# A change to a kernel

A Trainium2 kernel in raw Bass. Each change is traced through the code before it is run; then its result is given, and at the end why.

## The inputs

From the reference program:

~~~python
D_MODEL = 1024
BATCH = 1
SEQ = 1024
DEPTH = 2
N_MIXERS = 2
N_LRU_LAYERS = (DEPTH + N_MIXERS - 1) // N_MIXERS
N_RWKV_LAYERS = DEPTH // N_MIXERS
D_RNN = 1280
LRU_BLOCKS = 10
LRU_BLOCK = D_RNN // LRU_BLOCKS
CONV_WIDTH = 4
LRU_C = 8.0
LRU_MIN_RAD = 0.9
LRU_MAX_RAD = 0.999
RW_HEAD = 64
RW_HEADS = D_MODEL // RW_HEAD
LORA_DECAY = 64
LORA_AAA = 64
LORA_MV = 32
LORA_GATE = 160
N_SHIFT_MIX = 6
RW_GN_EPS = 64e-5
D_FF = ((8 * D_MODEL // 3 + 255) // 256) * 256
D_PLE = 256
RMS_EPS = 1e-6
_first_inputs = first_inputs
_narrow_inputs = first_inputs
DEPTH_2 = 1
CONV_WIDTH_2 = D_MODEL
CONV_SIZE = 31
SSM_WIDTH = D_MODEL // 2
SSM_GROUP = 16
SSM_GROUPS = SSM_WIDTH // SSM_GROUP
SSM_STATE = 64
DT_MIN = 0.001
DT_MAX = 0.1
LN_EPS = 1e-5
IN_SPLITS = (2 * CONV_WIDTH_2, CONV_WIDTH_2, SSM_WIDTH, SSM_WIDTH, D_MODEL, D_MODEL)
IN_WIDTH = sum(IN_SPLITS)
IN_OFFSETS = [int(v) for v in np.cumsum(IN_SPLITS)[:-1]]
_drawn_inputs = setup_inputs
def setup_inputs(seed=0):
    out = dict(first_inputs(seed))
    for name, value in second_inputs(seed + 1).items():
        if name != "x":
            out[name + "_2"] = value
    return out
def setup_inputs(seed=0):
    import zlib
    import numpy as np
    out = dict(_drawn_inputs(seed))
    spreads = {}
    factors = {'conv_b_2': 5.302,
     'conv_ln_gain_2': 3.648,
     'conv_ln_bias_2': 8.0,
     'ssm_lambda_re_2': 64.0,
     'ssm_lambda_im_2': 40.872,
     'ssm_log_dt_2': 44.208,
     'ssm_b_re_2': 57.296,
     'ssm_b_im_2': 58.672,
     'ssm_c_re_2': 58.928,
     'ssm_c_im_2': 56.64,
     'b_ssm_glu_2': 61.1,
     'post_norm_gain_2': 3.592}
    for name, (base, spread) in spreads.items():
        noise = np.random.default_rng([zlib.crc32(name.encode()), seed]).standard_normal(out[name].shape)
        drawn = base * np.exp(spread * noise) if base else spread * noise
        out[name] = jnp.asarray(drawn.astype(out[name].dtype))
    for name, factor in factors.items():
        out[name] = (out[name] * factor).astype(out[name].dtype)
    return out
~~~

## The kernel

This version passes the check below. Parts that the changes do not touch are left out, as marked.

~~~python
import numpy as np
import concourse.bass as bass
from concourse import mybir
from contextlib import ExitStack
P = 128
T = 1024
HALF = 512
D = 1024
DT = D // P
RNN = 1280
RT = RNN // P
FF = 2816
# ... lines 13 to 21 left out
CHUNK = 64
HEAD = 64
# ... lines 24 to 48 left out
    def at(self, n):
        return self.base + n
# ... lines 51 to 59 left out
def build(nc, A, out, stop=None, start=None):
# ... lines 61 to 64 left out
    with ctx:
# ... lines 66 to 93 left out
            def at(self, name, shape, dt, kib):
                return nc.alloc_sbuf_tensor_at(name, shape, dt, offset=self.base + int(kib * 1024))
# ... lines 96 to 119 left out
        pc = sb("rw_pc", [P, DT, T // CHUNK])
# ... lines 121 to 126 left out
        def after(name, n):
            s = sig(name)
            return s.sem, s.at(n)
        def tick(name, by=1):
            return sig(name).sem, by
# ... lines 132 to 145 left out
        class Flow:
# ... lines 147 to 193 left out
            def hi(self, act, upto):
                while self.next_hi <= min(upto, len(self.strips) - 1):
# ... lines 196 to 201 left out
                    act.activation(self.slot(whi, n), self.raw[n], ACT.Copy).then_inc(*tick("w_hi"))
# ... lines 203 to 213 left out
            def half(self, turn, h):
                return ps[self.bank_of[turn]][:, h, :]
# ... lines 216 to 219 left out
            def out(self, turn):
                return tick(f"ps_out_{self.bank_of[turn]}")
# ... lines 222 to 407 left out
        class FastOperand:
# ... lines 409 to 427 left out
            def high(self, act, i, j):
                act.wait_ge(*{0: after("n_raw", j + 1), 1: after("n_raw", 2 * j + 5), 4: after("n_raw", 2 * j + 6),
                              2: after("n_t", j + 1), 3: after("n_t", 2 * j + 6)}[i])
                act.activation(self.hx[i][:, j, :], self.lr[i][:, j, :], ACT.Copy).then_inc(*tick("n_hi"))
            def high_whole(self, act, i):
                act.wait_ge(*after("n_t", 16 if i == 6 else 20))
                act.activation(self.hx[i][:, :, :], self.lr[i][:, :, :], ACT.Copy).then_inc(*tick("n_hi"))
# ... lines 435 to 500 left out
        class LateOperand(FastOperand):
# ... lines 502 to 507 left out
            def high(self, act, i, j):
                act.wait_ge(*{0: after("n_raw", j + 1), 1: after("n_raw", j + 5), 2: after("n_t", j + 1)}[i])
                act.activation(self.hx[i][:, j, :], self.lr[i][:, j, :], ACT.Copy).then_inc(*tick("n_hi"))
            def high_whole(self, act, i):
                act.wait_ge(*(after("n_raw", 12) if i == 4 else after("n_t", {5: 8, 3: 12, 6: 16}[i])))
                act.activation(self.hx[i][:, :, :], self.lr[i][:, :, :], ACT.Copy).then_inc(*tick("n_hi"))
# ... lines 514 to 548 left out
        class FastFeed:
# ... lines 550 to 585 left out
            def emit(self, block, tail, ahead=3):
                W, X, Z, fast, lr = self.W, self.X, self.Z, self.fast, self.lr
# ... lines 588 to 590 left out
                e, s, hx, lx, units = fast.e, fast.s, fast.hx, fast.lx, fast.units
# ... lines 592 to 652 left out
                def _(act):
# ... lines 654 to 665 left out
                    def high(v, i):
                        act.wait_ge(*after(f"x7_in_{i}", 16 * v))
                        act.activation(part(hx, v, i), part(lr, v, i), ACT.Copy).then_inc(*tick("x7_hi"))
                    X.kept_first(act)
                    for q in range(count):
# ... lines 671 to 710 left out
                        if last:
                            act.wait_ge(*after("q_efree", count - inner))
                            Z.high(act, 4)
                            Z.high(act, 5)
# ... lines 715 to 720 left out
                    Z.high(act, 6)
                    Z.high(act, 7)
                    for m in range(2, DT):
                        Z.square(act, m)
                    act.wait_ge(*after("p_in", 16))
                    act.activation(ph, p, ACT.Copy).then_inc(*tick("p_hi"))
                    W.hi(act, at_proj[1])
                    Z.scalar_norm(act)
# ... lines 729 to 743 left out
                def _(dve):
                    def wide(h):
                        return X.rms[:, h * HALF:(h + 1) * HALF].unsqueeze(1).to_broadcast([P, 2, HALF])
# ... lines 747 to 804 left out
                    def low(v, i):
                        dve.wait_ge(*after("x7_hi", 7 * (v - 1) + i + 1))
                        dve.tensor_tensor(part(lx, v, i), part(lr, v, i), part(hx, v, i).bitcast(fp32), ALU.subtract)\
                           .then_inc(*tick("x7_lo"))
                    X.late(dve, fast)
                    for q in range(count):
# ... lines 811 to 826 left out
                        if not more:
                            dve.wait_ge(*after("w_mm", units[q][2] + 1))
                            Z.low(dve, 0)
                            Z.low(dve, 1)
                            Z.sum(dve, 1)
# ... lines 832 to 844 left out
                        if not more:
                            Z.low(dve, 2)
                            Z.low(dve, 3)
# ... lines 848 to 855 left out
                    for m in range(4, DT):
                        Z.low(dve, m)
                    for m in range(2, DT):
                        Z.sum(dve, m)
                    Z.vector_norm(dve)
                    for m in range(DT):
# ... lines 862 to 866 left out
                        Z.scaled(dve, t, at_gate[m]).then_inc(*W.out(W.turn_of[at_gate[m]]))
# ... lines 868 to 919 left out
        PAIRS = T // (2 * CHUNK)
        QD = dram("rw_arbkv", [PAIRS, P, DT, 5, 2 * CHUNK])
        def by_pair(m, j):
            return QD[:, :, m, j, :].rearrange("c p t -> p c t")
        def in_pairs(x):
            return x.rearrange("p (c t) -> p c t", t=2 * CHUNK)
# ... lines 926 to 933 left out
        class SsmPrepare:
            def __init__(self, W, over_h, at, va, cq, spare):
# ... lines 936 to 947 left out
                self.v = {n: over_h(f"sp_{n}", [P, SQ], fp32, 6 + 16 * f * k) for k, n in enumerate(
# ... lines 949 to 996 left out
            def states_out_of(self, act, c):
# ... lines 998 to 1001 left out
                act.activation(self.two[:, :, :].rearrange("p z n -> p (z n)"), W.flat(turn), ACT.Copy).then_inc(*W.out(turn))
# ... lines 1003 to 1020 left out
            def on_vector(self, dve):
# ... lines 1022 to 1072 left out
                def inputs():
                    def wideh(t):
                        return t.unsqueeze(2).to_broadcast([P, SQ, SSM_H])
# ... lines 1076 to 1098 left out
                def states_in(c):
# ... lines 1100 to 1104 left out
                    pr, pi = (pv[:, z, at, :].unsqueeze(3).to_broadcast(dims) for z in range(2))
                    br, bi = (bb[:, z, at, :].unsqueeze(2).to_broadcast(dims) for z in range(2))
                    cmul(self.va[:, 0, :, :, :], self.va[:, 1, :, :, :], pr, pi, br, bi, t, t)
                    dve.engine_nop().then_inc(*tick("sp_va"))
                def states_out(c):
# ... lines 1110 to 1115 left out
                    pr, pi = (pw[:, z, at, :].unsqueeze(3).to_broadcast(dims) for z in range(2))
                    cr, ci = (bc[:, 2 + z, at, :].unsqueeze(2).to_broadcast(dims) for z in range(2))
# ... lines 1118 to 1123 left out
                def feed(c):
# ... lines 1125 to 1127 left out
                    mul(self.dg[:, :, :], const[0:SSM_H, 0, 0:SSM_H].unsqueeze(1).to_broadcast(dims),
                        self.dd[:, 8 * c:8 * c + 8].unsqueeze(2).to_broadcast(dims))
# ... lines 1130 to 1138 left out
                def turn_table():
                    ch(dve.memset(rot[:, 0, :, 0:1], 1.0))
                    ch(dve.memset(rot[:, 1, :, 0:1], 0.0))
                    for i in range(7):
                        m = 1 << i
                        r = self.tmp[:, 0:SQ * m].rearrange("p (q c) -> p q c", q=SQ)
                        wr, wi = (rp[:, 3 + i, z, :].unsqueeze(2).to_broadcast([P, SQ, m]) for z in range(2))
# ... lines 1146 to 1175 left out
        GATE_AT = (0, 1, 2, 3) + tuple(4 + j for j in GATE_OVER)
        KEPT = [f"op_out_{n}_{z}" for n in ("rr", "ks", "aa", "ab", "vv") for z in range(2)]
        KEPT += ["scan_in_a", "scan_in_b", "sc_const"]
        for name in KEPT:
            sig(name)
# ... lines 1181 to 1187 stand in the diff
                self.level = at("sc_level", [P, 5, CHUNK], fp32, 184.75)
                self.first = at("sc_first", [P, CHUNK], fp32, 96.5)
                self.eye = at("sc_eye", [P, CHUNK], fp32, 97)
# ... lines 1191 to 1201 stand in the diff
            MU = {"r": 0, "w": 1, "k": 2, "v": 3, "a": 4, "g": 5}
            def __init__(self, W, xh, xl, tail, pre, stage, early, late, prepare, last_rv, scan):
                self.W, self.xh, self.xl, self.tail, self.pre, self.stage, self.prepare = W, xh, xl, tail, pre, stage, prepare
                self.last_rv, self.scan = last_rv, scan
                tail.next = self
# ... lines 1207 to 1257 left out
            def part(self, pe, n, turn, tiles, xs, signal):
                self.W.enter(pe, turn)
                for i, (j, (h_, l_)) in enumerate(zip(tiles, xs)):
# ... lines 1261 to 1265 left out
            def side(self, pe, m):
# ... lines 1267 to 1272 left out
                for wp, xp in ((whi, xh), (whi, xl), (wlo, xh)):
                    for h in range(2):
                        for j, t in enumerate(turns):
                            rows = slice(j * HEAD, (j + 1) * HEAD)
# ... lines 1277 to 1281 left out
            def gate_part(self, pe, n, turn, i, signal):
# ... lines 1283 to 1286 left out
                for k, (w, x) in enumerate(products):
# ... lines 1288 to 1292 left out
            def scaled(self, dve, j, moved):
# ... lines 1294 to 1296 left out
                groups = (("w", slice(0, HEAD)), ("a", slice(HEAD, P))) if j == 0 else (("g", slice(0, P)),)
                for i, (name, cols) in enumerate(groups):
                    width = cols.stop - cols.start
                    s = self.mu(name) if moved else self.mu1[:, self.MU[name] * DT:(self.MU[name] + 1) * DT]
                    op = dve.tensor_tensor(w[:, :, cols], w[:, :, cols], s.unsqueeze(2).to_broadcast([P, DT, width]), ALU.mult)
# ... lines 1302 to 1323 left out
            def emit(self, block, last_read):
# ... lines 1325 to 1332 left out
                def by_chunk(x):
                    return x.rearrange("p (c t) -> p c t", t=CHUNK)
# ... lines 1335 to 1356 left out
                def _(sp):
# ... lines 1358 to 1375 left out
                    def store(m):
# ... lines 1377 to 1379 left out
                        for i, (name, j) in enumerate((("ks", 0), ("aa", 2), ("rr", 1), ("ab", 3))):
                            sp.wait_ge(*after("op_q", 4 * m + i + 1))
                            if m == DT - 2:
                                sp.dma_start(scan.ops[:, m, j, :], L[name](z)[:, 0:2 * CHUNK])\
                                  .then_inc(*tick("op_out_rr_0" if name == "rr" else "scan_in_b", 16))
# ... lines 1385 to 1389 left out
                    def store_first_pair(m):
                        for i, (name, j) in enumerate((("ks", 0), ("aa", 2), ("rr", 1), ("ab", 3))):
                            sp.wait_ge(*after("op_q", 4 * m + i + 1))
                            src = r_tile(m) if name == "rr" else L[name](m % 2)
                            sp.dma_start(scan.ops[:, m, j, :], src[:, 0:2 * CHUNK]).then_inc(*tick("scan_in_b", 16))
                    def scan_first():
# ... lines 1396 to 1403 left out
                        for k, name in ((0, "scan_in_a"), (4, "scan_in_b")):
# ... lines 1405 to 1407 left out
                        sp.dma_start(scan.ops[:, DT - 2:DT, 4, :], QD[0, :, DT - 2:DT, 4, :]).then_inc(*tick("scan_in_b", 16))
# ... lines 1409 to 1485 left out
                def _(act):
                    def x_high(z, k, src):
                        act.wait_ge(*x_free(z, k))
                        act.activation(xh[:, k, :], src, ACT.Copy).then_inc(*tick("tm_hi"))
# ... lines 1490 to 1508 left out
                    def hidden(j):
                        p = pre[j % 2]
                        act.wait_ge(*after("lora_pre", j + 1))
                        if j == 0:
                            act.activation(p[0:HEAD, :], p[0:HEAD, :], ACT.Tanh).then_inc(*tick("lora_act"))
# ... lines 1514 to 1516 left out
                        act.activation(hid[j][0], p, ACT.Copy).then_inc(*tick("lora_hi"))
                    def put(key, turn, dst):
# ... lines 1519 to 1522 left out
                        act.activation(stage[j % 3], W.flat(turn), ACT.Copy).then_inc(*W.out(turn))
                        act.wait_ge(*W.freed(turn))
                        act.dma_start(dst, in_pairs(stage[j % 3])).then_inc(*tick(f"tm_out_{j % 3}", 16))
                    def put_gate(j):
# ... lines 1527 to 1530 left out
                        act.activation(gates_kept[j], W.flat(turn), ACT.Copy).then_inc(*W.out(turn))
                    def key_out(m):
# ... lines 1533 to 1540 left out
                        act.activation(L["ks"](z), W.flat(turn), ACT.Copy).then_inc(*W.out(turn))
# ... lines 1542 to 1558 left out
                    def powers(m):
# ... lines 1560 to 1567 left out
                        act.activation(pex[:, z, :, 1:1 + CHUNK], by_chunk(L["ss"](z)), ACT.Exp, scale=-DECAY).then_inc(*tick("op_p"))
                        act.wait_ge(*after("op_p", m + 1))
                        act.activation(L["ss"](z), L["ss"](z), ACT.Exp, scale=DECAY).then_inc(*tick("op_pi"))
                        for e in range(2):
                            act.activation(pc[(1 - e) * HEAD:(2 - e) * HEAD, m, :], pex[e * HEAD:(e + 1) * HEAD, z, :, CHUNK], ACT.Copy)\
# ... lines 1573 to 1641 left out
                def _(dve):
# ... lines 1643 to 1703 left out
                    def finish_keys(m):
# ... lines 1705 to 1712 left out
                        dve.scalar_tensor_tensor(out=by_chunk(ks), in0=by_chunk(kk), scalar=-1.0, in1=pex[:, z, :, 0:CHUNK],
                                                 op0=ALU.mult, op1=ALU.mult).then_inc(*tick("op_q"))
                    def finish_rest(m):
# ... lines 1716 to 1722 left out
                        dve.tensor_tensor(by_chunk(rr), by_chunk(rr), pex[:, z, :, 1:1 + CHUNK], ALU.mult).then_inc(*tick("op_q"))
# ... lines 1724 to 1757 left out
                    dve.memset(reset[:, 0:T:CHUNK], 0.0).then_inc(*tick("op_consts"))
# ... lines 1759 to 1793 left out
        def first_layer():
            PART = (5, 5)
            with ExitStack() as c:
# ... lines 1797 to 1815 left out
                fh = [at(f"fast0_xh{i}", [P, 4, HALF], r32, k) for i, k in enumerate(places)]
                fl = [at(f"fast0_xl{i}", [P, 4, HALF], r32, k + 8) for i, k in enumerate(places)]
                fr = [at(f"fast0_xr{i}", [P, 4, HALF], fp32, k + 8) for i, k in enumerate(places)]
# ... lines 1819 to 1836 left out
                pex = at("op_p", [P, 2, T // CHUNK, 1 + CHUNK], fp32, 136)
                ks, sw, ss, aa = (at(f"op_{n}", [P, 2, T], fp32, 144.25 + 8 * k) for k, n in enumerate(("k", "w", "s", "a")))
# ... lines 1839 to 1843 left out
                X = Operand(W, 0, "norm_mix0", xh, xl, rms[:, 0, :], rms[:, 1, :])
                Y = FastOperand(W, "norm_ffn0", fh, fl, fr, ftmp[:, :], rms[:, 0, :], rms[:, 1, :])
                Z = Operand(W, 1, "norm_ple0", zh, zl, rms[:, 0, :], up[:, :], gate[:, :], rms[:, 1, :])
# ... lines 1847 to 1860 left out
                F = FastFeed(W, 0, fast, Y, Z, fr, (p[:, :, :], ph[:, :, :], pl_[:, :, :], gate[:, :], up[:, :], fg))
# ... lines 1862 to 1876 left out
                with nc.Block() as block:
                    @block.sync
                    def _(sp):
# ... lines 1880 to 1888 left out
                        for n in range(RT):
                            if n >= 2:
                                sp.wait_ge(*after("lru_mm", n - 1))
                            for j, name in enumerate(("gate_a", "gate_x")):
# ... lines 1893 to 1900 left out
                    def _(pe):
                        def lru_gates(n):
                            pe.wait_ge(*after(f"gw_in_{n % 2}", 32 * (n // 2 + 1)))
                            pe.wait_ge(*after("conv", 4 * n + 4))
                            for j, t in enumerate(gate_turns[n]):
# ... lines 1906 to 1941 left out
                    def _(act):
# ... lines 1943 to 1955 left out
                        def y_high(n):
# ... lines 1957 to 1959 left out
                            act.activation(ys[n][0], raw_y[n], ACT.Copy).then_inc(*tick("y_hi"))
# ... lines 1961 to 1993 left out
                        for m, s in enumerate(at_out[0]):
# ... lines 1995 to 1997 left out
                        for m, s in enumerate(at_out[1]):
# ... lines 1999 to 2014 left out
                    def _(pl):
# ... lines 2016 to 2028 left out
                        for m, s in enumerate(at_out[0]):
# ... lines 2030 to 2032 left out
                        for m, s in enumerate(at_out[1]):
# ... lines 2034 to 2040 left out
                    def _(dve):
# ... lines 2042 to 2046 left out
                        for n, v in enumerate((RMS_EPS, GN_EPS, LN_EPS, 0.0, RMS_EPS * RMS_EPS)):
# ... lines 2048 to 2084 left out
                        def conv(n):
                            if n > 0:
                                dve.wait_ge(*after("conv", 4 * n))
                            dve.tensor_copy(rec[:, 0:3], col(9, n).to_broadcast([P, 3])).then_inc(*tick("rec_lead"))
# ... lines 2089 to 2141 left out
                        for m, s in enumerate(at_out[0]):
                            add(0, m, s)
                        for m, s in enumerate(at_out[1]):
# ... lines 2145 to 2168 left out
                W.passed()
                operands_passed(2)
        @stage
        def rwkv_scan(QD, pc, o, room):
            NC = T // CHUNK
# ... lines 2174 to 2180 stand in the diff
                                                           room.S, room.grown)
            bank = [ps[b // 2][:, b % 2, :] for b in range(8)]
            eight = [b.rearrange("p (m t) -> p m t", m=DT) for b in bank]
            four = [b.rearrange("p (m t) -> p m t", m=4) for b in bank]
            paired = [b.rearrange("p (e g t) -> p e g t", e=2, g=4) for b in bank]
# ... lines 2186 to 2189 left out
            def half(e):
                return slice(e * HEAD, (e + 1) * HEAD)
            def by_m(t):
                return t.unsqueeze(1).to_broadcast([P, DT, CHUNK])
            def part(t, l, b):
                return t.rearrange("p m (g b c) -> p (m g) b c", b=2, c=2 << l)[:, :, b, :]
            def part_of_tile(t, l, b):
                return t.rearrange("p (g b c) -> p g b c", b=2, c=2 << l)[:, :, b, :]
            def part_of_two(t, l):
                return t.rearrange("p e (g b c) -> p e g b c", b=2, c=2 << l)[:, :, :, 0, :]
# ... lines 2200 to 2208 left out
            for n in PERIODS:
                for j in range(5):
                    if step(n, j) is not None:
                        order[step(n, j)] = len(order)
                        if STEPS[j][1] < LEVELS - 1:
# ... lines 2214 to 2232 left out
            for n in PERIODS:
                if chunk(n - 3) and n - 3 < NC - 1:
                    claim(("S", n - 3))
                if chunk(n + 1):
                    claim_score(n + 1)
                if chunk(n - 2):
                    claim(("Z", n - 2))
                if turned_in(n, 2):
                    claim_time(*turned_in(n, 2))
                if chunk(n - 2):
                    claim(("U", n - 2), 2)
# ... lines 2244 to 2246 left out
            def place(key):
                return 4 + turn[key] % RING
# ... lines 2249 to 2254 left out
            def out(key):
                return tick(f"ring_{turn[key] % RING}")
# ... lines 2257 to 2259 left out
            with nc.Block() as block:
                @block.sync
                def _(sp):
# ... lines 2263 to 2265 left out
                    def load_a(n):
                        sp.wait_ge(*after("sc_raw", 2 * n + 2))
                        sp.wait_ge(*after("sc_first", 2 * n + 2))
                        for e in range(2):
                            sp.dma_start(G[half(1 - e), n % 4, e, :, 0:CHUNK], QD[n // 2, half(e), :, AT, (n % 2) * CHUNK:(n % 2 + 1) * CHUNK])\
# ... lines 2271 to 2290 left out
                def _(pe):
                    def score(n):
                        x = ops[:, :, :, (n % 2) * CHUNK:(n % 2 + 1) * CHUNK]
                        for h in range(2):
                            if n < 2:
                                pe.wait_ge(*(after("scan_in_a", 16) if h == 0 else after("scan_in_b", 144)))
# ... lines 2297 to 2303 left out
                            for m in range(4 * h, 4 * h + 4):
                                for z, src in enumerate((BT, KT)):
                                    for e in range(2):
                                        r = half(1 - e if z == 0 else e)
                                        mm = pe.matmul(four[place(("score", n, h, e))][r, m - 4 * h, :].rearrange("p (j t) -> p j t", j=2),
# ... lines 2309 to 2311 left out
                    def in_time(p, name):
# ... lines 2313 to 2317 left out
                        for m in range(DT):
                            for e in range(2):
                                mm = pe.transpose(eight[place(("time", p, name, e))][:, m, :],
                                                  ops[half(e), m, TURNED[name], :], seye[half(e), :])
                        mm.then_inc(*tick("pe_time"))
                    def grow(w):
# ... lines 2324 to 2329 left out
                        pe.wait_ge(*after("sc_NT", iw + 1))
                        for m in range(DT):
                            mw = pe.matmul(part_of_two(paired[iw % 2][half(m % 2), :, m // 2, :], lw), NT[:, iw % NTS, m, :],
                                           part_of_two(XT[:, cw % TURNS, :, m, :], lw), start=True, stop=True)
                        mw.then_inc(*tick("pe_W"))
                    def spread(x):
                        cx, lx = x
                        ix = order[x]
                        pe.wait_ge(*after("sc_W", 4 * ix + 4))
# ... lines 2339 to 2347 stand in the diff
                            grow(w)
                        if x is not None:
                            spread(x)
                    def zed(n):
                        pe.wait_ge(*gone(("score", n, 1, 1)))
# ... lines 2353 to 2355 left out
                        enter(pe, ("Z", n))
                        for m in range(DT):
                            for e in range(2):
                                mm = pe.matmul(eight[place(("Z", n))][half(e), m, :], G[:, n % 4, e, m, 0:CHUNK], UV[:, n % 4, e, m, :],
                                               start=True, stop=True)
                        mm.then_inc(*tick("pe_Z"))
                    def u_step(n):
                        pe.wait_ge(*after("sc_XX", order[n, LEVELS - 1] + 1))
                        pe.wait_ge(*gone(("Z", n)))
# ... lines 2365 to 2371 stand in the diff
                        pe.wait_ge(*gone(("U", n)))
                        pe.wait_ge(*gone(("time", n // 2, "B", 1)))
                        enter(pe, ("S", n))
                        for m in range(DT):
                            for e in range(2):
                                mm = pe.matmul(eight[place(("S", n))][half(1 - e), m, :], BK[:, n % 4, e, m, :], UV[:, n % 4, e, m, :],
                                               start=True, stop=True)
                        mm.then_inc(*tick("pe_S"))
                    def out_of_state(n):
# ... lines 2381 to 2384 left out
                        for m in range(DT):
                            for e in range(2):
                                mm = pe.matmul(eight[place(("y", n))][half(e), m, :], UV[half(1 - e), n % 4, e, m, :],
                                               rt[half(1 - e), m, a * CHUNK:(a + 1) * CHUNK],
                                               start=(m == 0), stop=False, skip_group_check=True)
                        mm.then_inc(*tick("pe_ys"))
                    def out_of_scores(n):
                        pe.wait_ge(*gone(("U", n)))
                        for m in range(DT):
                            for e in range(2):
                                mm = pe.matmul(eight[place(("y", n))][half(e), m, :], UV[:, n % 4, e, m, :],
                                               G[:, n % 4, e, m, CHUNK:2 * CHUNK], start=False, stop=(m == DT - 1), skip_group_check=True)
# ... lines 2397 to 2422 left out
                def _(act):
                    def w_out(w):
                        if w is None:
                            return
                        c, l = w
                        i = order[w]
                        act.wait_ge(*after("pe_W", i + 1))
                        if c == 0:
# ... lines 2431 to 2437 stand in the diff
                        if n == 2:
                            act.wait_ge(*after("op_out_aa_0", 0))
                        if n >= 4:
                            act.wait_ge(*after("sc_NT", order[n - 4, LEVELS - 1] + 1))
                        for e in range(2):
                            act.activation(Gx[n % 4][half(1 - e), :, :], G[half(1 - e), n % 4, e, :, 0:CHUNK], ACT.Copy).then_inc(*tick("sc_raw"))
                    def time_out(p, name, e, a):
                        dst = UV if name == "V" else BK
                        act.wait_ge(*after("pe_time", 3 * p + 1 + ("K", "B", "V").index(name)))
                        if p >= 2:
                            act.wait_ge(*(after("pe_y", 2 * p - 2) if name == "V" else after("pe_S", 2 * p - 3 + a)))
                        act.activation(dst[half(1 - e if name == "B" else e), (2 * p + a) % 4, e, :, :],
                                       eight[place(("time", p, name, e))][half(a), :, :], ACT.Copy).then_inc(*out(("time", p, name, e)))
                    def z_out(n):
# ... lines 2452 to 2458 stand in the diff
                           .then_inc(*out(("U", n)))
                    def y_out(n):
                        act.wait_ge(*after("pe_y", n + 1))
                        act.activation(o[:, :, n * CHUNK:(n + 1) * CHUNK], eight[place(("y", n))], ACT.Copy).then_inc(*out(("y", n)))
                    to_gx(0)
# ... lines 2464 to 2491 left out
                        if chunk(n - 2):
                            u_out(n - 2)
                        if not even and turned_in(n, 4):
                            for e in range(2):
                                time_out(*turned_in(n, 4), e, 0)
                @block.gpsimd
# ... lines 2498 to 2511 stand in the diff
                            if e == 1:
                                pl.wait_ge(*after("sc_first", 2 * n + 1))
                            pl.tensor_tensor(XX[half(e), n % 4, :, :], G[half(1 - e), n % 4, e, :, 0:CHUNK], by_m(sfirst[:, :])[half(1 - e), :, :],
                                             ALU.mult).then_inc(*tick("sc_first"))
                        pl.wait_ge(*after("sc_first", 2 * n + 2))
                        pl.tensor_tensor(x, x, by_m(seye[:, :]), ALU.add).then_inc(*tick("sc_eye_added"))
                    def level(w):
# ... lines 2519 to 2522 left out
                        pl.wait_ge(*after("sc_raw", 2 * n + 2))
                        if i >= NTS:
                            pl.wait_ge(*after("pe_W", i - NTS + 1))
                        pl.tensor_tensor(NT[:, i % NTS, :, :], Gx[n % 4], by_m(slevel[:, l, :]), ALU.mult)\
# ... lines 2527 to 2543 stand in the diff
                        if chunk(n + 1):
                            begin(n + 1)
                @block.vector
                def _(dve):
                    def score_out(n):
# ... lines 2549 to 2551 left out
                        for h in range(2):
# ... lines 2553 to 2555 left out
                            for e in range(2):
                                dve.tensor_tensor(G[:, n % 4, e, 4 * h:4 * h + 4, :], four[place(("score", n, h, e))],
                                                  smask[:, :, :].rearrange("p a t -> p (a t)").unsqueeze(1).to_broadcast([P, 4, P]),
                                                  ALU.mult).then_inc(*out(("score", n, h, e)))
                    def turn_over(n, name):
                        for e in range(2):
                            dve.transpose(XT[half(1 - e), n % TURNS, e, :, :].rearrange("p m t -> p (m t)"),
                                          XX[half(e), n % 4, :, :].rearrange("p m t -> p (m t)")).then_inc(*tick(name))
                    def turned(n):
                        dve.wait_ge(*after("sc_eye_added", n + 1))
                        if n >= TURNS:
                            dve.wait_ge(*after("pe_W", order[n - TURNS, LEVELS - 1] + 1))
                        turn_over(n, "sc_turned")
                    def x_out(x):
# ... lines 2570 to 2576 left out
                        mine = part(XX[:, n % 4, :, :], l, 1)
                        dve.tensor_tensor(mine, part(eight[2 + k % 2], l, 1), mine, ALU.add).then_inc(*tick("sc_XX"))
                        if l < LEVELS - 1:
                            dve.wait_ge(*after("sc_XX", k + 1))
                            turn_over(n, "sc_XT")
                    def u_out(n):
                        dve.wait_ge(*after("pe_U", n + 1))
                        dve.tensor_copy(UV[half(0), n % 4, 1, :, :], eight[place(("U", n))][half(0), :, :]).then_inc(*out(("U", n)))
                    def state_out(n):
# ... lines 2586 to 2599 stand in the diff
                    dve.wait_ge(*after("sc_clear", 1))
                    dve.wait_ge(*after("sc_const", 64))
                    score_out(0)
                    turned(0)
                    for n in PERIODS:
                        x_out(before(n, 0))
                        if chunk(n - 3) and n - 3 < NC - 1:
                            state_out(n - 3)
                        x_out(before(n, 1))
                        if chunk(n + 1):
                            score_out(n + 1)
                        x_out(before(n, 2))
                        x_out(before(n, 3))
                        if chunk(n + 1):
# ... lines 2614 to 2617 left out
            passed({"sc_const": 64, "scan_in_a": 16, "scan_in_b": 144})
            passed({f"at_in_{k}": 32 * ((NC - k + 3) // 4) for k in range(4)})
            passed({"rt_in": 32 * PAIRS, "sc_SU": 2 * NC, "pe_score": 2 * NC, "pe_time": 3 * PAIRS, "sc_raw": 2 * NC, "sc_first": 2 * NC, "sc_turned": 2 * NC,
                    "sc_XT": 2 * len(turned_order), "sc_zero": LEVELS})
            passed({n: 16 * (PAIRS - 1) for n in ("ops_in_ar", "ops_in_bk", "ops_in_v")})
            passed({f"ring_{b}": sum(incs[b::RING]) for b in range(RING)})
            passed({n: len(order) for n in ("pe_W", "pe_XX", "sc_NT", "sc_XX")})
            passed({"sc_W": 4 * len(order), "sc_clear": 1})
            passed({n: NC for n in ("sc_eye_added", "pe_Z", "pe_U", "pe_ys", "pe_y", "sc_S")})
            passed({"pe_S": NC - 1})
        class TimeMixOut:
# ... lines 2629 to 2636 left out
            def emit(self, block, Y, fast):
# ... lines 2638 to 2696 left out
                def _(act):
# ... lines 2698 to 2702 left out
                    def roots(q):
                        for k in (2 * q, 2 * q + 1):
# ... lines 2705 to 2707 left out
                            act.activation(self.rs[k % 4], W.flat(self.vars[k]), ACT.Ln, scale=1.0 / HEAD, bias=eps[:, 1:2])\
# ... lines 2709 to 2712 left out
                    def high(k):
                        act.wait_ge(*after("ro_gated", k + 1))
                        act.activation(self.hi[:, k, :], o[:, k, :], ACT.Copy).then_inc(*tick("ro_hi"))
# ... lines 2716 to 2736 left out
                    for m, n in enumerate(at):
# ... lines 2738 to 2749 left out
                def _(pl):
                    for m, n in enumerate(at):
# ... lines 2752 to 2758 left out
                def _(dve):
                    def centre(k):
                        dve.wait_ge(*after("ro_sum", k + 1))
                        dve.scalar_tensor_tensor(out=o[:, k, :], in0=W.flat(self.sums[k]), scalar=-1.0 / HEAD, in1=o[:, k, :],
# ... lines 2763 to 2786 left out
                    for m, n in enumerate(at):
# ... lines 2788 to 2857 left out
        class HybridIn:
            LEAD = TAPS - 1
            AT_ONCE = 7
            def __init__(self, W, xh, xl, tail, room):
# ... lines 2862 to 2873 left out
                for j, (kind, i) in enumerate(self.order):
# ... lines 2875 to 2881 left out
            def emit(self, block, last_read):
# ... lines 2883 to 2889 left out
                func = {"zc": ACT.Silu, "u": ACT.Copy, "zs": ACT.Silu, "gc": ACT.Sigmoid, "gs": ACT.Sigmoid}
# ... lines 2891 to 2943 left out
                def _(act):
# ... lines 2945 to 2952 left out
                    for m in range(DT):
                        act.wait_ge(*after("x12", m + 1))
                        act.activation(xh[:, m, :], tmp[m % 2], ACT.Copy).then_inc(*tick("x12_hi"))
# ... lines 2956 to 3089 left out
        def second_layer():
            with ExitStack() as c:
# ... lines 3092 to 3124 left out
                X = LateOperand(W, "norm_ffn1", fh, fl, fr, None, rms[:, 0, :], rms[:, 1, :])
                Z = Operand(W, 0, "norm_ple1", zh, zl, rms[:, 0, :], up[:, :], gate[:, :], rms[:, 1, :])
# ... lines 3127 to 3148 left out
        def hybrid():
            with ExitStack() as c:
# ... lines 3151 to 3174 left out
                with nc.Block() as block:
# ... lines 3176 to 3254 left out
                    def _(act):
# ... lines 3256 to 3263 left out
                        def y_high(m):
                            act.wait_ge(*after("glu_z", m + 1))
                            act.wait_ge(*after("w_mm", at_glu[-1] + 1))
                            act.activation(yh[:, m, :], y[:, m, :], ACT.Copy).then_inc(*tick("y_hi"))
                        def c_high(k):
                            act.wait_ge(*after("ln_y", k + 1))
                            act.activation(ch[:, k, :], H[:, k, :], ACT.Copy).then_inc(*tick("c_hi"))
# ... lines 3271 to 3287 left out
                        for m in range(DT):
                            W.hi(act, at_so[m] + 2)
                            act.wait_ge(*after("co_added", m + 1))
                            act.activation(mh[:, m, :], H[:, m, :], ACT.Copy).then_inc(*tick("m_hi"))
# ... lines 3292 to 3390 left out
        class SsmTail:
# ... lines 3392 to 3400 left out
            def high(self, act, m, y):
                act.wait_ge(*after("sy_t", m + 1))
                act.activation(self.yh[:, m, :], y[:, m, :], ACT.Copy).then_inc(*tick("y_hi"))
# ... lines 3404 to 3409 left out
        def ssm(block, at, early, y, tail):
# ... lines 3411 to 3437 left out
            def _(pe):
# ... lines 3439 to 3463 left out
                def place(k, g):
                    return ps[3 - k % 2][:, g % 2, (g // 2) * P:(g // 2 + 1) * P]
# ... lines 3466 to 3519 left out
            def _(act):
                def turned(k):
                    act.wait_ge(*after("pe_ut", k + 1))
                    act.activation(ut[:, 8 * k:8 * k + 8, :].rearrange("p g c -> p (g c)"), flat[1], ACT.Copy).then_inc(*tick("su_t"))
                def states(k):
# ... lines 3525 to 3527 left out
                    act.activation(b[:, k % 2, :, :, :].rearrange("p z q c -> p (z q c)"), flat[2], ACT.Copy).then_inc(*tick("sb_b"))
                def chunks(k):
# ... lines 3530 to 3532 left out
                    act.activation(uc[:, k % 2, :, :, :].rearrange("p g j h -> p j g h"),
                                   flat[0].rearrange("p (j g h) -> p j g h", j=SC, g=8), ACT.Copy).then_inc(*tick("su_c"))
# ... lines 3535 to 3690 left out
~~~

## The check

Each version is built for the chip and then run in the instruction-level simulator with its race detector on. The run must end, and the outputs must be finite and agree with the reference within bounds. A version can fail by a data race, a semaphore race, a deadlock, NaN or inf, wrong values, a read of memory that it has not written, or a refusal by the build. The simulator fills memory that was never written with NaN and refuses most reads of bytes that still belong to an earlier tile.

## Change 1, to the kernel above

~~~diff
--- before.py
+++ after.py
@@ -1181,7 +1181,7 @@
         class ScanRoom:
             def __init__(self, at):
                 self.G = at("sc_G", [P, 4, 2, DT, P], fp32, 32)
-                self.Z = at("sc_Z", [P, 2, DT, HEAD], fp32, 64)
+                self.Z = at("sc_Z", [P, DT, HEAD], fp32, 64)
                 self.ops = at("sc_ops", [P, DT, 5, 2 * CHUNK], fp32, 72)
                 self.rt = at("sc_rt", [P, DT, 2 * CHUNK], fp32, 92)
                 self.mask = at("sc_mask", [P, 2, CHUNK], fp32, 96)
@@ -1191,11 +1191,11 @@
                 self.UV = at("sc_UV", [P, 4, 2, DT, HEAD], fp32, 97.25)
                 self.XX = at("sc_XX", [P, 4, DT, CHUNK], fp32, 113.25)
                 self.XT = at("sc_XT", [P, 3, 2, DT, CHUNK], fp32, 121.25)
-                self.NT = at("sc_NT", [P, 5, DT, CHUNK], fp32, 133.25)
-                self.Wt = [at(f"sc_Wt{l}", [P, DT, CHUNK], fp32, k) for l, k in enumerate((144.25, 146.25, 150.25, 68, 70))]
-                self.grown = at("sc_grown", [P, DT, HEAD], fp32, 148.25)
+                self.NT = at("sc_NT", [P, 4, DT, CHUNK], fp32, 133.25)
+                self.Wt = [at(f"sc_Wt{l}", [P, DT, 2, CHUNK], fp32, k) for l, k in enumerate((144.25, 172.25, 148.25, 176.25, 68))]
+                self.grown = at("sc_grown", [P, DT, HEAD], fp32, 141.25)
                 self.BK = at("sc_BK", [P, 4, 2, DT, HEAD], fp32, 152.25)
-                self.S = at("sc_S", [P, 2, DT, HEAD], fp32, 176.25)
+                self.S = at("sc_S", [P, DT, HEAD], fp32, 66)
                 early, late = at("sc_Gx", [P, 2, DT, CHUNK], fp32, 180.25), at("sc_Gy", [P, 2, DT, CHUNK], fp32, 168.25)
                 self.Gx = [early[:, 0, :, :], early[:, 1, :, :], late[:, 0, :, :], late[:, 1, :, :]]
         class TimeMixIn:
@@ -2174,7 +2174,7 @@
             PAIRS = NC // 2
             LEVELS = 5
             RING = 4
-            NTS = 5
+            NTS = 4
             TURNS = 3
             smask, slevel, sfirst, seye, ops, rt = room.mask, room.level, room.first, room.eye, room.ops, room.rt
             G, BK, UV, XX, XT, Gx, NT, Wt, Z, S, grown = (room.G, room.BK, room.UV, room.XX, room.XT, room.Gx, room.NT, room.Wt, room.Z,
@@ -2339,9 +2339,8 @@
                         if ix >= 2:
                             pe.wait_ge(*after("sc_XX", ix - 1))
                         for m in range(DT):
-                            for e in range(2):
-                                mx = pe.matmul(part_of_tile(eight[2 + ix % 2][half(e), m, :], lx, 1), Wt[lx][half(e), m, :],
-                                               part_of_tile(XX[half(e), cx % 4, m, :], lx, 1), start=True, stop=True)
+                            mx = pe.matmul(part_of_tile(eight[2 + ix % 2][:, m, :], lx, 1), Wt[lx][:, m, :, :],
+                                           part_of_tile(XX[:, cx % 4, m, :], lx, 1), start=True, stop=True)
                         mx.then_inc(*tick("pe_XX"))
                     def inverse(w, x):
                         if w is not None:
@@ -2365,7 +2364,7 @@
                         enter(pe, ("U", n))
                         for m in range(DT):
                             for e in range(2):
-                                mm = pe.matmul(eight[place(("U", n))][half(1 - e), m, :], XX[half(e), n % 4, m, :], Z[half(e), n % 2, m, :],
+                                mm = pe.matmul(eight[place(("U", n))][half(1 - e), m, :], XX[half(e), n % 4, m, :], Z[half(e), m, :],
                                                start=True, stop=True)
                         mm.then_inc(*tick("pe_U"))
                     def state(n):
@@ -2431,7 +2430,7 @@
                             act.wait_ge(*after("sc_zero", l + 1))
                         for q in range(2):
                             for e in range(2):
-                                act.activation(part_of_two(Wt[l][half(e), q:DT:2, :], l), part_of_two(paired[i % 2][half(q), e, :, :], l),
+                                act.activation(part_of_two(Wt[l][half(e), q:DT:2, e, :], l), part_of_two(paired[i % 2][half(q), e, :, :], l),
                                                ACT.Copy).then_inc(*tick("sc_W"))
                     def to_gx(n):
                         act.wait_ge(*gone(("score", n, 1, 1)))
@@ -2452,7 +2451,9 @@
                         act.wait_ge(*after("pe_Z", n + 1))
                         if n == 0:
                             act.wait_ge(*after("op_out_ab_0", 0))
-                        act.activation(Z[:, n % 2, :, :], eight[place(("Z", n))], ACT.Copy).then_inc(*out(("Z", n)))
+                        if n >= 1:
+                            act.wait_ge(*after("pe_U", n))
+                        act.activation(Z[:, :, :], eight[place(("Z", n))], ACT.Copy).then_inc(*out(("Z", n)))
                     def u_out(n):
                         act.wait_ge(*after("pe_U", n + 1))
                         act.activation(UV[half(1), n % 4, 0, :, :], eight[place(("U", n))][half(1), :, :], ACT.Copy)\
@@ -2498,14 +2499,16 @@
                 def _(pl):
                     def zero(l):
                         pl.wait_ge(*after(("op_out_ks_0", "op_out_ks_0", "op_out_ks_1", "op_out_ab_1", "op_out_ab_1")[l], 0))
-                        pl.memset(Wt[l][:, :, :], 0.0).then_inc(*tick("sc_zero"))
+                        if l >= 1:
+                            pl.wait_ge(*after("scan_in_b", 144))
+                        pl.memset(Wt[l][:, :, :, :], 0.0).then_inc(*tick("sc_zero"))
                     def begin(n):
                         x = XX[:, n % 4, :, :]
                         pl.wait_ge(*gone(("score", n, 1, 1)))
                         if n >= 4:
                             pl.wait_ge(*after("pe_U", n - 3))
                         if n == 0:
-                            pl.wait_ge(*after("sc_zero", 2))
+                            pl.wait_ge(*after("sc_zero", 1))
                         else:
                             pl.wait_ge(*after("sc_NT", max(i for (c, l), i in order.items() if c + LAG[l] < n) + 1))
                         for e in range(2):
@@ -2527,17 +2530,16 @@
                           .then_inc(*tick("sc_NT"))
                     def keep(n):
                         pl.wait_ge(*gone(("S", n)))
-                        pl.tensor_tensor(S[:, 1 - n % 2, :, :], grown[:, :, :], pc[:, :, n:n + 1].to_broadcast([P, DT, HEAD]), ALU.mult)\
+                        pl.tensor_tensor(S[:, :, :], grown[:, :, :], pc[:, :, n:n + 1].to_broadcast([P, DT, HEAD]), ALU.mult)\
                           .then_inc(*tick("sc_S"))
                     zero(0)
-                    zero(1)
                     pl.wait_ge(*after("sc_const", 64))
                     begin(0)
                     for n in PERIODS:
                         for j in range(5):
                             level(step(n, j))
                             if n == 0 and j == 0:
-                                for l in range(2, LEVELS):
+                                for l in range(1, LEVELS):
                                     zero(l)
                             if j == 1 and chunk(n - 3) and n - 3 < NC - 1:
                                 keep(n - 3)
@@ -2586,14 +2588,14 @@
                         a = n % 2
                         dve.wait_ge(*after("pe_S", n + 1))
                         dve.wait_ge(*after("sc_S", n + 1))
-                        dve.tensor_tensor(grown[:, :, :], eight[place(("S", n))], S[:, a, :, :], ALU.add).then_inc(*out(("S", n)))
+                        dve.tensor_tensor(grown[:, :, :], eight[place(("S", n))], S[:, :, :], ALU.add).then_inc(*out(("S", n)))
                         dve.wait_ge(*gone(("S", n)))
                         if n >= 3:
                             dve.wait_ge(*after("pe_y", n - 2))
                         for e in range(2):
                             dve.tensor_tensor(UV[half(1 - e), (n + 1) % 4, e, :, :], grown[half(1 - e), :, :],
                                               pc[half(1 - e), :, n:n + 1].to_broadcast([HEAD, DT, HEAD]), ALU.mult).then_inc(*tick("sc_SU"))
-                    dve.memset(S[:, 0, :, :], 0.0).then_inc(*tick("sc_S"))
+                    dve.memset(S[:, :, :], 0.0).then_inc(*tick("sc_S"))
                     for e in range(2):
                         dve.memset(UV[half(1 - e), 0, e, :, :], 0.0).then_inc(*tick("sc_SU"))
                     dve.memset(XT[:, :, :, :, :], 0.0).then_inc(*tick("sc_clear"))
~~~

### Trace

1. The hunks, in order.
- `ScanRoom` top: `Z` shrinks from two slots to one (2 KiB at 64).
- `ScanRoom` below: `NT` goes from 5 to 4 slots. Each `Wt[l]` doubles to [P, DT, 2, CHUNK], at 144.25, 172.25, 148.25, 176.25 and 68. `grown` moves from 148.25 to 141.25. `S` becomes one slot and moves from 176.25 to 66.
- `NTS = 4`.
- `spread`: one 128-row matmul per `m` replaces two 64-row ones, in banks `2 + ix % 2`.
- `u_step`: reads `Z[half(e), m, :]`.
- `w_out`: writes `Wt[l][half(e), q:DT:2, e, :]`.
- `z_out`: a new wait on `pe_U` at n for n >= 1.
- `zero`: for l >= 1 a new wait `scan_in_b` 144. `begin(0)` waits for `sc_zero` 1.
- `keep`, `state_out`, the first memset: a single `S`. Only `zero(0)` stays in front of `begin(0)`.

2. Layout of the scan in KiB. `G` is 4*2*8*128*4 = 32 KiB, 32 to 64. `Z` is 64 to 66, `S` 66 to 68, `Wt[4]` (8*2*64*4 = 4 KiB) 68 to 72, `ops` 72 to 92, `rt` 92 to 96. `XT` ends at 133.25, `NT` is 133.25 to 141.25, `grown` 141.25 to 143.25. `Wt[0]` is 144.25 to 148.25, `Wt[2]` 148.25 to 152.25, `BK` 152.25 to 168.25, `sc_Gy` 168.25 to 172.25, `Wt[1]` 172.25 to 176.25, `Wt[3]` 176.25 to 180.25, `sc_Gx` from 180.25. Within the scan nothing overlaps.

3. Is the wide matmul legal and equal? `Wt[lx][:, m, :, :]` gives K = 128 rows and 2*64 = 128 stationary columns. The output is 128 partitions and a half-stepped run of at most 64 columns in one bank. The rows of half 0 hold data only in columns e = 0, those of half 1 only in e = 1, and `zero` fills the rest with 0.0. The other head therefore adds exact zeros, provided that `XX` is finite. `begin` writes both halves of `XX` before use. The result matches the two separate products.

4. Does `w_out` meet an unzeroed tile? For c == 0 it waits `sc_zero` at l + 1, and Pool issues zero(0), zero(1) to zero(4) in that order. Level l is covered, and later chunks follow on the same act queue. The total stays LEVELS = 5, as `passed` has it.

5. Can the new waits lock? Pool issues zero(1) after `level(step(0, 0))`. It needs `scan_in_b` 144, nine DMAs issued in the stage before, and PE's `score` needs the same value. No scan step feeds those DMAs, so no cycle forms there.

6. `NT` slots: `level` with i >= 4 waits `pe_W` i - 3, so slot i % 4 has been read by matmul i - 4. For i = 4 that is `pe_W` 1. `grow` of step i - 4 needs `sc_NT` i - 3, incremented four levels earlier on Pool. The printed waits point backwards.

7. Single `Z`: z_out(1) waits `pe_U` 1, which u_step(0) gives after reading `Z`. z_out(2) waits 2, and z_out(15) waits 15. u_step(n - 1) needs z_out(n - 1) only, an earlier period. The overwrite is ordered.

8. Single `S`: state_out(n) waits `sc_S` n + 1 and reads `S`, incrementing the S ring. keep(n) waits gone(("S", n)) before it writes `S`. state_out(1) waits `sc_S` 2, so it sees keep(0) and cannot overwrite `grown` too early. The chain holds at n = 0, at n = 7 and up to n = 14, the last.

9. What occupied the moved addresses in the stage before? The printed tiles are `op_k` at 144.25, `op_w` at 152.25, `op_s` at 160.25, `op_a` at 168.25, each [P, 2, T] fp32 = 8 KiB, so 4 KiB per z. `op_p` is 136 to 144.125. `grown` at 141.25 lies in `op_p`, which the printed lines use only from engines. `Wt[0]` lies in `op_k` z = 0 and waits `op_out_ks_0`. `Wt[2]` lies in `op_k` z = 1 and waits `op_out_ks_1`. Both are guarded.

10. `Wt[1]` at 172.25 to 176.25 is exactly `op_a` z = 1. Which store reads it? The store loop names `("aa", 2)`, and the signals `op_out_aa_0` and `op_out_aa_1` are in `KEPT`, so they remain pending into the scan. to_gx(2) shows the same map: it waits `op_out_aa_0` before writing at 168.25, z = 0. But zero(1) waits `op_out_ks_0`, the second entry of a tuple that was not altered for the new address, plus `scan_in_b` 144.

11. Does `scan_in_b` 144 cover it? Its DMAs are first-pair copies `src[:, 0:2 * CHUNK]` and reads of `QD`. store_first_pair covers only columns 0 to 127 of z = 1 for the last m. The store of the rest of `aa` to `QD` counts on another semaphore. The Trainium skill's DMA page states that DMAs on one queue are not ordered in completion and that only the full increment shows that one has finished. A count on `scan_in_b` does not stand in for `op_out_aa_1`. Lines around 1358 to 1403 that could add a wait are left out.

12. `S` at 66 to 68: who held it? z_out(0), which writes from 64, waits `op_out_ab_0`. The old zero(3) and zero(4), at 68 and 70, waited `op_out_ab_1`. That places `ab` z = 0 at 64 to 68 and z = 1 at 68 to 72. The definition is left out, but both guards agree on it. `dve.memset(S[:, :, :], 0.0)` is the first printed instruction of the vector block and has no wait before it. The old `S` at 176.25 needed none. Now the memset can overwrite bytes 66 to 68 while the store of `ab` z = 0, read by a DMA, is still pending. The `sc_S` increment comes after the write, and z_out's wait is on another engine and later.

13. Does the block boundary close it? The passing code waits on these kept signals inside the scan before touching the same regions, and the names are deliberately kept across the stage. An engine-level boundary says nothing of the completion of these DMAs; the skill's DMA page gives the completion semaphore as the ordering.

14. Weighing. The block-diagonal product, the `NT` ring, `Z`, `S` and `grown` within the scan all close. Two relocations do not: the vector memset of `S` over `ab` z = 0 with no wait, met first, and Pool's zero(1) over `op_a` z = 1 under the signal of `ks`. Either is an engine write beside a DMA read that nothing printed orders. The forecast is a data race at the start of the scan. The remaining doubt lies in the left-out store lines.

Verdict before the run: it fails with a data race (chance of passing: 14 in 100).

### Result

The version failed with a data race.

~~~text
RaceCondition: Single-core race (core 0)
WRITE(sc_S_339) without proper synchronization with prior op READ(tm_stage_288) that updates signal6 to 65, but this WRITE only waited on signal6 >= 49. The prior op is SDMA packets on HWDGE queue of SP (qSPDynamicHW) engines 0,1,2,3,4,5,6,7,8,9,10,11,12,13,14,15 (#285 on engine 0).
Prior Instruction I-9174 :  SP DMACopy out=[dt.float32@rw_arbkv_set+4224:[[5120, 128], [655360, 8], [1, 128]]] in=[dt.float32@tm_stage_288_set:[[2048, 128], [128, 8], [1, 128]]] queue=qSPDynamicHW mode=Copy oob_is_err=True cce_op=AluOpType.bypass single_packet=False ant_dge_precooked=True  update:S[signal6]+=16
Current Instruction I-18323 : DVE Memset out=[dt.float32@sc_S_339_set:[[512, 128], [1, 512]]] mode=Const constant=0  update:S[signal60]++1
~~~

## Trying a fix

Step 12: `sc_S` is the memset at 66 KiB. The prior READ's offset 4224 is m = 6, j = 3, the `ab` store from z = 0; signal6, likely `op_out_ab_0`, needs 65 against 49. Its wait must precede the memset. Steps 10 and 11: `zero(1)` needs `op_out_aa_1`.

~~~diff
--- before.py
+++ after.py
@@ -2499,5 +2499,5 @@
                 def _(pl):
                     def zero(l):
-                        pl.wait_ge(*after(("op_out_ks_0", "op_out_ks_0", "op_out_ks_1", "op_out_ab_1", "op_out_ab_1")[l], 0))
+                        pl.wait_ge(*after(("op_out_ks_0", "op_out_aa_1", "op_out_ks_1", "op_out_ab_1", "op_out_ab_1")[l], 0))
                         if l >= 1:
                             pl.wait_ge(*after("scan_in_b", 144))
@@ -2596,4 +2596,5 @@
                             dve.tensor_tensor(UV[half(1 - e), (n + 1) % 4, e, :, :], grown[half(1 - e), :, :],
                                               pc[half(1 - e), :, n:n + 1].to_broadcast([HEAD, DT, HEAD]), ALU.mult).then_inc(*tick("sc_SU"))
+                    dve.wait_ge(*after("op_out_ab_0", 0))
                     dve.memset(S[:, :, :], 0.0).then_inc(*tick("sc_S"))
                     for e in range(2):
~~~

The vector queue now waits for the full `op_out_ab_0` count before touching 66 to 68, and Pool for `op_out_aa_1` before 172.25 to 176.25. No scan step feeds either store, so no cycle forms, and no count or address changes. `Wt[3]` takes the bytes the old `S` cleared without a wait. The remaining risk is a hidden fault in the four-slot `NT` ring or in left-out users of 172.25 to 176.25. Chance of passing: 84 in 100.

The patched version passed the check.

The run confirms the wait before the `S` memset, though not on a chip. It cures the race; the vector queue's other clears and `score_out(0)` now stand behind the same wait, though `S` is first read in `state_out(0)`. No run tested the `op_out_aa_1` edit alone, so that `zero(1)` needs it is not shown. "`Wt[3]` takes the bytes the old `S` cleared": the old memset cleared slot 0, 176.25 to 178.25, half of them. That `aa` has a pending store, and that `scan_in_b` 144 does not already order its read, rests on left-out lines.

## Why change 1 failed

The rule is in the Trainium skill's DMA page: only the full completion count says that a DMA has finished. The passing kernel was protected by the place of `S` at 176.25, and by `z_out`, which waits on `op_out_ab_0` before its first write from 64. A chip could be harmed too: the store could carry zeros into `QD`.

The trace in hindsight. The forecast was right. Step 12 decided it, and it holds: `ab` z = 0 at 64 to 68, `S` inside it, and a memset without a wait. Steps 11 and 12 rested on left-out store lines and on the unseen definition of `ab`, inferred from two guards; the result settles that z = 0 lies under `S`. Step 13's answer about the block boundary is borne out, since the checker saw this DMA's read unordered across it.

Step 11 goes too far. What must end there is a read, and within one ring a later packet's write, to a semaphore too, comes after an earlier packet's read. A full count that includes a later DMA on all the same rings would order it. Whether the `scan_in_b` DMAs follow the store of `aa` z = 1 in that way rests on left-out lines.

Step 7 says that `u_step(n - 1)` needs `z_out(n - 1)` only; the printed lines also wait for `sc_XX`. The patched run ended, so no deadlock came of it.

The second suspect, from step 10, is `zero(1)` at 172.25 under `op_out_ks_0`. No run reports it. The patched version names `op_out_aa_1` for that level. The `NT` ring, which the forecast of the fix still doubted, passed with four slots.

To carry over. When a scratch tile moves to an address that an earlier stage's DMA still reads, check every first writer on every engine, initial memsets included, for an order after that read: a wait on that DMA's full completion count, made by the writer's engine or passed on to it by another engine's semaphore. A full count that includes a later DMA on all the same rings also orders the read. The signal of an unrelated or earlier store does not, and neither does another engine's wait that is not passed on to the writer.
